# Conditioned transformer block with attention, state-space mixing and squared-ReLU feed-forward

A Trainium2 kernel in Tile, and a series of changes to it. Each change is traced through the code, then its result is given.

Each GEMM streams fp32 weight tiles by DMA into `wraw`, and `split` turns each into a `hi` tile (ScalarE copy) and a `lo` tile (VectorE subtraction), so TensorE sums hi-hi, hi-lo and lo-hi products in PSUM. `gemm_t`, `gemm_d` and `gemm_n` each hold four one-bank accumulators that the caller evacuates. Side work (modulation vectors, attention, the state-space scan, activations) sits in lanes, and `step()` pops jobs from every lane at its rate after each weight unit. Large intermediates share named one-slot tags such as `S3`, `S4` and `X16`. Tile derives the semaphores from the traced accesses, and `issue_after` adds order on one engine.

## The kernel

This version passes the check below. Parts that the changes do not touch are left out, as marked.

~~~python
import math
from contextlib import ExitStack, nullcontext
import numpy as np
import concourse.bacc as bacc
import concourse.bass as bass
import concourse.tile as tile
from concourse import mybir
from concourse.bass_utils import run_bass_kernel_spmd as _run
from concourse.masks import make_identity
F32 = mybir.dt.float32
F32R = mybir.dt.float32r
I32 = mybir.dt.int32
AF = mybir.ActivationFunctionType
OP = mybir.AluOpType
AX = mybir.AxisListType
P = 128
S = 256
D = 2048
KT = D // P
DFF = 8192
H = 8
EPS = 1e-6
NEG = -1e30
MAGIC = 12582912.0
# ... lines 25 to 32 left out
GELU_A = math.sqrt(0.044715)
GELU_B = math.sqrt(2.0 / math.pi)
VL = 383
OFF = 300
HOT = 4000
OF1 = 3000
SR1 = .27
SR2 = 1.4
SC = 1.0
NS = 2
SL = 18
R1 = .92
R2 = .56
R3 = .0
R4 = .5
RS0 = .6
RS1 = .3
RS2 = .3
GR = (4, 6, 6)
RAT = 1.5
RSS = .43
RPA = .95
RWO = .6
RM = 1.05
NP = 4
TW = 3
TF = 3
def _bucket_onehot():
    d = np.arange(256)
    nf = np.maximum(d, 1).astype(np.float32)
    large = 16 + (np.log(nf / np.float32(16)) / np.float32(math.log(8.0)) * np.float32(16)).astype(np.int32)
    b = np.where(d < 16, d, np.minimum(large, 31))
    oh = np.zeros((32, VL), np.float32)
    oh[b, 255 - d] = 1.0
    return oh
class Kern:
    def __init__(self, ctx, tc, a, out):
        self.tc, self.nc, self.a, self.out = tc, tc.nc, a, out
        e = ctx.enter_context
        self.cp = e(tc.tile_pool(name="cp", bufs=1))
        self.big = e(tc.tile_pool(name="big", bufs=1))
        self.wp = e(tc.tile_pool(name="wp", bufs=3))
        self.ps = e(tc.tile_pool(name="ps", bufs=1, space=bass.MemoryType.PSUM))
        self.dr = e(tc.tile_pool(name="dr", bufs=1, space=bass.MemoryType.DRAM))
        self.lanes = {}
        self.early = True
        self.last = self.gate = self.hgate = self.agate = None
        self.gates = []
        self.done = []
        self.want = lambda kt: None
    def hot(self):
        return self.tc.high_priority(offset=HOT)
    def bank(self, name):
        return self.ps.tile([P, 512], F32, name=name, tag="mm", bufs=5)
    def aux(self, name):
        return self.ps.tile([P, 512], F32, name=name, tag="ax", bufs=3)
    def tmp(self, name):
        return self.bank(name) if self.early else self.aux(name)
    def slot(self, tag, shape, dt=F32, name=None):
        return self.big.tile(shape, dt, name=name or tag, tag=tag, bufs=1)
    def after(self, ins=None):
        return self.tc.issue_after(ins.ins) if ins else nullcontext()
    def pin(self, ins):
        return self.tc.keep_in_program_order(ins)
    def idle(self, n):
        o = self.aux("unread")[:, 0:S]
        for _ in range(n):
            with self.after(self.adac):
                self.nc.tensor.matmul(o, self.whi[:, 0:P], self.whi[:, 0:S], start=True, stop=True)
    def lane(self, name, jobs, rate, credit=0.0):
        self.lanes[name] = [list(jobs), rate, credit]
    def pace(self, name, rate):
        self.lanes[name][1] = rate
    def step(self):
        for ln in self.lanes.values():
            ln[2] = min(ln[2] + ln[1], 3.0)
            while ln[0] and ln[2] >= 1.0:
                ln[2] -= 1.0
                ln[0].pop(0)()
    def flush(self, *names):
        for n in names or list(self.lanes):
            while self.lanes[n][0]:
                self.lanes[n][0].pop(0)()
    def load(self, src, kt, c0):
        w = self.wp.tile([P, 1024], F32, name="wraw", tag="wraw", bufs=7)
        if isinstance(kt, list):
            rows = src[kt[0] * P:(kt[0] + 2) * P, c0:c0 + 512].rearrange("(k p) c -> p k c", p=P)
            self.last = self.nc.sync.dma_start(w.rearrange("p (k c) -> p k c", k=2), rows)
        else:
            self.last = self.nc.sync.dma_start(w, src[kt * P:(kt + 1) * P, c0:c0 + 1024])
        return w
    def split(self, hi, lo, src):
        with self.after(self.hgate):
            h = self.nc.scalar.copy(hi, src)
        with self.after(self.gate):
            s = self.nc.vector.tensor_sub(lo, src, hi.bitcast(F32))
        self.done.append((s, h))
        return s
    def stream(self, src, kts, c0, homes=()):
        homes = list(homes)
        for kt in kts:
            with self.tc.high_priority(offset=OFF):
                w = self.load(src, kt, c0)
                if homes:
                    hi, lo = homes.pop(0)
                else:
                    hi = self.wp.tile([P, 1024], F32R, name="whi", tag="whi", bufs=4)
                    lo = self.wp.tile([P, 1024], F32R, name="wlo", tag="wlo", bufs=4)
                self.gate, self.hgate = self.gates.pop(0) if self.gates else (None, None)
                self.split(hi, lo, w)
                self.gate = self.hgate = None
            if not isinstance(kt, list):
                self.want(kt)
            yield kt, hi, lo
            self.step()
    def gemm_t(self, src, kts, c0, xh, xl, koff=0, mid={}, homes=()):
        nc = self.nc
        banks = [self.bank(f"pt{b}") for b in range(4)]
        n = len(kts)
        for i, (kt, hi, lo) in enumerate(self.stream(src, kts, c0, homes)):
            kx = kt - koff
            if i in mid:
                mid[i]()
            for blk in range(8):
                o = banks[blk // 2][:, (blk % 2) * S:(blk % 2 + 1) * S]
                c = slice(blk * P, (blk + 1) * P)
                st, sp = i == 0 and blk % 2 == 0, i == n - 1
                nc.tensor.matmul(o, hi[:, c], xh[:, kx, :], start=st, stop=False, skip_group_check=True)
                nc.tensor.matmul(o, hi[:, c], xl[:, kx, :], start=False, stop=False, skip_group_check=True)
                self.mm = nc.tensor.matmul(o, lo[:, c], xh[:, kx, :], start=False, stop=sp, skip_group_check=True)
                if blk == 3:
                    self.mid = self.mm
            self.whi = hi
        return banks
    def gemm_d(self, src, kts, c0, x2):
        nc = self.nc
        banks = [self.bank(f"pd{b}") for b in range(4)]
        pairs = self.pairs(list(kts))
        n = len(pairs)
        for i, (ks, hi, lo) in enumerate(self.stream(src, pairs, c0)):
            for blk in range(4):
                for k, kt in enumerate(ks):
                    c = slice(512 * k + blk * P, 512 * k + (blk + 1) * P)
                    nc.tensor.matmul(banks[blk], hi[:, c], x2[:, :, kt, :], start=i + k == 0, stop=False,
                                     skip_group_check=True)
                    self.mm = nc.tensor.matmul(banks[blk][:, S:2 * S], lo[:, c], x2[:, 0, kt, :], start=False,
                                               stop=i == n - 1 and k == 1, skip_group_check=True)
        return banks
    def gemm_n(self, src, kts, c0, xh, xl, koff=0, tail=1):
        nc = self.nc
        banks = [self.bank(f"pn{b}") for b in range(4)]
        n = len(kts)
        held, prev = [], None
        for i, unit in enumerate(self.stream(src, kts, c0)):
            u = (i,) + unit
            held.append(u)
            for t in range(2):
                if t and n - tail <= i < n - 1:
                    continue
                tk = slice(t * P, (t + 1) * P)
                for s in range(2):
                    o = banks[t * 2 + s]
                    c = slice(s * 512, (s + 1) * 512)
                    for q, kt, hi, lo in held if t else [u]:
                        kx = kt - koff
                        with self.after(prev if tail > 1 and i == n - 1 and t + s else None):
                            nc.tensor.matmul(o, xh[:, kx, tk], hi[:, c], start=q == 0, stop=False)
                            nc.tensor.matmul(o, xl[:, kx, tk], hi[:, c], start=False, stop=False)
                            self.mm = last = nc.tensor.matmul(o, xh[:, kx, tk], lo[:, c], start=False, stop=q == n - 1)
                    prev = last
                if t:
                    held = []
        return banks
    def ada_first(self, j, kt, done, home=None, gate=None):
# ... lines 207 to 209 left out
        def load(i):
            if home is None:
                w = st[i] = self.wp.tile([P, 1024], F32, name="wraw", tag="wraw", bufs=7)
            else:
                w = st[i] = home[i]
            with self.after(self.last):
                ld = nc.sync.dma_start(w, self.a["wan"][j, kt, i])
            if self.early or home is not None:
                self.last = ld
# ... lines 219 to 232 left out
        def fold(gate=None):
            pc = self.tmp("adac")
            with self.after(gate):
                self.adac = nc.tensor.matmul(pc[:, 0:1], st["acc"], self.ones[:, 0:1], start=True, stop=True)
            done(pc[:, 0:1])
        return ([(lambda i=i: load(i), lambda i=i: total(i)) for i in range(2)], fold, lambda: st["last"])
    def ada_job(self, vec, k0, n, done, ring=None):
        nc, v = self.nc, self.nc.vector
        pc = self.cp.tile([P, 2 * n], F32, name="pc", tag=f"pc{n}", bufs=3)
        st = {}
        def load(i):
            w = st[i] = ring.pop(0) if ring else self.wp.tile([P, 1024], F32, name="wraw", tag="wraw", bufs=7)
            r0 = vec * D + (k0 + i // 2) * P
            with self.after(self.last):
                ld = nc.sync.dma_start(w, self.a["wat"][r0:r0 + P, (i % 2) * 1024:(i % 2 + 1) * 1024])
            if self.early:
                self.last = ld
        def total(i):
            w = st.pop(i)
            with self.after(self.agate or (None if self.early else self.done[-1][0])):
                v.scalar_tensor_tensor(w, w, 1.0, self.cb[:, (i % 2) * 1024:(i % 2 + 1) * 1024], op0=OP.mult,
                                       op1=OP.mult, accum_out=pc[:, i:i + 1])
            if i == 2 * n - 1:
                s = self.cp.tile([P, n], F32, name="pcs", tag=f"pcs{n}", bufs=2)
                v.tensor_add(s, pc[:, 0::2], pc[:, 1::2])
                done(s)
        return [(lambda i=i: load(i), lambda i=i: total(i)) for i in range(2 * n)]
    def shift_job(self, row, wb):
        nc, v = self.nc, self.nc.vector
        st = {}
        def load(i):
            w = st[i] = self.wp.tile([P, 1024], F32, name="wraw", tag="wraw", bufs=7)
            with self.after(self.last):
                nc.sync.dma_start(w, self.a["w1t"][i])
# ... lines 267 to 274 left out
    def ada_wide(self, vec, k0, n, done, ring):
        nc, v = self.nc, self.nc.vector
        pc = self.cp.tile([P, n], F32, name="pw", tag=f"pw{n}", bufs=3)
        st = {}
        def load(i):
            w = st[i] = ring.pop(0)
            r0 = vec * D + (k0 + i) * P
            for h in range(2):
                with self.after(self.last):
                    nc.sync.dma_start(w[:, h * 1024:(h + 1) * 1024],
                                      self.a["wat"][r0:r0 + P, h * 1024:(h + 1) * 1024])
        def total(i):
            w = st.pop(i)
            with self.after(self.done[-1][0]):
                v.scalar_tensor_tensor(w, w, 1.0, self.cb, op0=OP.mult, op1=OP.mult, accum_out=pc[:, i:i + 1])
            if i == n - 1:
                done(pc)
        return [(lambda i=i: load(i), lambda i=i: total(i)) for i in range(n)]
    def ahead(self, units):
        def job(i):
            if i < len(units):
                units[i][0]()
            if i:
                units[i - 1][1]()
        return [lambda i=i: job(i) for i in range(len(units) + 1)]
    def ringed(self, units, free):
        loads = [u[0] for u in units if u[0]]
        free = dict(free)
        jobs = []
        def first():
            for i in free[None]:
                loads[i]()
        def job(n, total):
            total()
            for i in free.get(n, ()):
                loads[i]()
        jobs.append(first)
        n = 0
        for ld, total in units:
            if ld:
                jobs.append(lambda n=n, total=total: job(n, total))
                n += 1
            else:
                jobs.append(total)
        return jobs
    def ada_bcast(self, cols, dst, gate=None):
        p = self.aux("adab")
        for i in range(4):
            with self.after(gate):
                self.nc.tensor.matmul(p[:, i * P:(i + 1) * P], cols[:, i:i + 1].to_broadcast([P, P]), self.ident,
                                      start=True, stop=True)
        self.nc.scalar.copy(dst, p)
    def col(self, name, n):
        return self.cp.tile([P, n], F32, name=name, tag=name)
# ... lines 329 to 357 left out
    def load_x(self):
        self.x = self.slot("X16", [P, 2, D], name="x")
        def piece(t, c):
            with self.after(None if self.early else self.last):
                self.nc.sync.dma_start(self.x[:, t, c], self.a["x"][0, t * P:(t + 1) * P, c])
        return [lambda t=t, c=c: piece(t, slice(c, c + 1024)) for c in (0, 1024) for t in range(2)]
    def rstd(self, ss, n, name):
        nc = self.nc
        v = self.cp.tile([P, n], F32, name=name + "v", tag=name + "v")
        s = self.cp.tile([P, n], F32, name=name + "s", tag=name + "s")
        t = self.cp.tile([P, n], F32, name=name + "t", tag=name + "t")
        nc.vector.tensor_scalar(v, ss, 1.0 / D, EPS, op0=OP.mult, op1=OP.add)
        self.sq_last = nc.scalar.activation(s, v, AF.Sqrt)
        nc.vector.reciprocal(s, s)
        nc.vector.scalar_tensor_tensor(t, s, -0.5, s, op0=OP.mult, op1=OP.mult)
        nc.vector.tensor_mul(t, t, v)
        self.rs_last = nc.vector.scalar_tensor_tensor(s, t, 1.5, s, op0=OP.add, op1=OP.mult)
        return s
# ... lines 376 to 393 left out
    def scale1(self, k0, gate=None, n=2):
        x = self.x[:, k0:k0 + n, :]
        with self.after(gate):
            self.nc.vector.tensor_mul(x, x, self.R[:, None, :].to_broadcast([P, n, S]))
    def make_h1(self, k0, A, B, n=2):
        nc = self.nc
        h = self.big.tile([P, 2, S], F32, name="htmp", tag="htmp", bufs=1)
# ... lines 401 to 405 left out
    def bias_prep(self):
# ... lines 407 to 409 left out
        vec = self.cp.tile([P, 3, H], F32, name="bvec", tag="bvec")
        rb = self.cp.tile([32, H], F32, name="rb", tag="rb")
# ... lines 412 to 419 left out
    def bias_write(self):
# ... lines 421 to 424 left out
        row = self.dr.tile([1, 3 * P * H], F32, name="scr1")
        nc.gpsimd.dma_start(row[0].rearrange("(c p h) -> p c h", p=P, h=H), vec)
        self.scr = self.dr.tile([32, 3 * P * H], F32, name="scr")
# ... lines 428 to 457 left out
    def ssm_params(self):
# ... lines 459 to 494 left out
        AB = self.col("AB", 128)
        A = AB.rearrange("p (c k j) -> p c k j", c=2, k=2)
# ... lines 497 to 525 left out
    def ssm_load(self):
        self.spar = self.s4[:, 0:96]
        self.nc.gpsimd.dma_start(self.spar, self.a["spar"][:, 0:96])
        self.d2 = self.col("d2", 32)
        self.nc.gpsimd.dma_start(self.d2, self.a["spar"][:, 96:128])
# ... lines 531 to 537 left out
    def ssm_cc(self):
        self.drain(8)
        self.cc = self.slot("QT", [P, 2, 32, 4, 16], name="cc")
        for i in range(2):
            self.nc.scalar.activation(self.cc[:, i, :, 0, :], self.ct[:, i], AF.Copy, scale=1.0 - 2.0 * i)
    def cmul(self, orr, oi, ar, ai, xr, xi, neg=False):
        v = self.nc.vector
        n = int(np.prod(xr.shape[2:]))
# ... lines 546 to 557 left out
    def parts(self, build, part):
        ops = []
        def job(i):
            if i == 0:
                ops.extend(build(part))
            with self.after(self.done[-1][0]):
                for op in ops[2 * i:2 * i + 2]:
                    op()
        return [lambda i=i: job(i) for i in range(3)]
# ... lines 567 to 599 left out
        def diag():
            self.RT = self.slot("RT", [P, 32, 64], name="rt")
            with self.after(self.done[-1][0]):
                v.tensor_mul(self.RT, self.id2[:, None, :].to_broadcast([P, 32, 64]),
                             self.d2[:, :, None].to_broadcast([P, 32, 64]))
        def spread(b):
            nr = self.tt[:, b % 2].rearrange("p (i j s c) -> p i j s c", i=2, s=4, c=16)
            for i in range(2):
                nc.scalar.copy(nr[:, i], self.cmp[:, 2 + i, 8 * b:8 * b + 8, None, :].to_broadcast([P, 8, 4, 16]))
# ... lines 609 to 623 left out
        def first():
            diag()
            spread(0)
        def rest(b):
            if b < 3:
                spread(b + 1)
            block(b)
        return [first] + [lambda b=b: rest(b) for b in range(4)]
    def ssm_builds(self):
        return ([self.bias_prep, self.ssm_load_bc] + [lambda: None] * 3 + [self.bias_write]
                + sum([self.parts(self.ssm_build1, i) for i in range(4)], []) + [self.ssm_cc]
                + sum([self.parts(self.ssm_build3, i) for i in (0, 1)], [])
                + [lambda i=i, b=b: self.ssm_build2(i, b) for i in range(2) for b in range(4)] + self.ssm_build4())
    def pairs(self, kts):
        return [kts[i:i + 2] for i in range(0, len(kts), 2)]
    def make_h(self, x, kts, A, B, gate=None, to=None):
        nc = self.nc
        self.h_lo = []
        ah, al = to or (self.ah, self.al)
        for ks in self.pairs(kts):
            p = self.tmp("trh")
            for k, kt in enumerate(ks):
                for t in range(2):
                    with self.after(gate):
                        nc.tensor.transpose(p[:, k * S + t * P:k * S + (t + 1) * P],
                                            x[:, t, kt * P:(kt + 1) * P], self.ident)
            h = self.big.tile([P, 2, S], F32, name="htmp", tag="htmp", bufs=1)
            for k, kt in enumerate(ks):
                if B is None:
                    nc.scalar.activation(h[:, k, :], p[:, k * S:(k + 1) * S], AF.Copy, scale=A[:, kt:kt + 1])
                else:
                    nc.scalar.activation(h[:, k, :], p[:, k * S:(k + 1) * S], AF.Identity,
                                         scale=A[:, kt:kt + 1], bias=B[:, kt:kt + 1])
            o = slice(ks[0], ks[-1] + 1)
            self.h_lo.append(self.split(ah[:, o, :], al[:, o, :], h[:, 0:len(ks), :]))
    def attn1(self, h):
# ... lines 660 to 668 left out
        st = self.cp.tile([P, 6], F32, name="ast", tag="ast", bufs=2)
# ... lines 670 to 692 left out
    def attn_jobs(self):
        def job(*fs):
            def run():
                for f, h in fs:
                    f(h)
            return run
# ... lines 699 to 711 left out
    def hop_in(self):
        self.U2 = self.slot("S4", [P, 4, 512], name="u2")
        self.hop(False, self.nc.gpsimd)
    def hop_out(self):
        self.yT = self.slot("S3", [P, 4, 8, 64], name="yT")
        self.hop(True, self.nc.gpsimd)
    def ssm_start(self):
        self.rw = self.slot("SV", [P, 4, 512], name="rw")
        self.sri = self.slot("S3", [P, 2, 2, 512], name="sri")
        self.tbl = self.slot("T", [P, 2, 2, 512], name="tbl")
        self.nc.vector.memset(self.sri.rearrange("p e i (j c) -> p (e i j) c", c=64)[:, :, 0:1], 0.0)
# ... lines 723 to 786 left out
    def ssm_gelu(self):
        nc, v = self.nc, self.nc.vector
        for h in range(4):
            y = self.U2[:, h, :]
            t = self.big.tile([P, 512], F32, name="gt", tag="htmp", bufs=1)
# ... lines 792 to 797 left out
    def body(self):
# ... lines 799 to 824 left out
        def fin_scale(vec, A, g, k0, n):
            s = slice(k0, k0 + n)
            def f(acc):
                v.tensor_add(A[:, s], acc, self.bada[vec][:, s])
                v.scalar_tensor_tensor(A[:, s], A[:, s], 1.0, g()[:, s], op0=OP.add, op1=OP.mult)
            return f
        def fin_shift(vec, B, k0, n):
            s = slice(k0, k0 + n)
            return lambda acc: v.tensor_add(B[:, s], acc, self.bada[vec][:, s])
        def mod1(k0, n, ring):
            return (self.ada_wide(1, k0, n, fin_scale(1, A1, lambda: self.gmix, k0, n), ring)
                    + self.ada_wide(0, k0, n, fin_shift(0, B1, k0, n), ring))
        def mod2(ch):
            return (self.ada_job(4, 4 * ch, 4, fin_scale(4, A2, lambda: self.gmlp, 4 * ch, 4))
                    + self.ada_job(3, 4 * ch, 4, fin_shift(3, B2, 4 * ch, 4)))
        groups = []
        for n in GR:
            groups.append((sum(GR[:len(groups)]), n))
        def modn(kt, home=None, gates=(None, None)):
            return (self.ada_first(1, kt, fin_scale(1, A1, lambda: self.gmix, kt, 1), home and home[0:2], gates[0]),
                    self.ada_first(0, kt, fin_shift(0, B1, kt, 1), home and home[2:4], gates[1]))
        def totals(parts):
            for units, fold, last in parts:
                for ld, tot in units:
                    tot()
            for units, fold, last in parts:
                fold(parts[1][2]())
# ... lines 852 to 871 left out
        def follow(kt):
            def f():
                with self.tc.high_priority(offset=OF1):
                    parts = modn(kt, homes[kt], (self.mid, self.mm))
                    for units, fold, last in parts:
                        for ld, tot in units:
                            ld()
                    self.scale1(kt, n=1)
                    totals(parts)
                    self.idle(8)
                    self.make_h1(kt, A1, B1, 1)
                    self.gates = [(None, self.acopy)] + ([(None, self.done[-1][1])] * 3 if kt == 3 else [])
            return f
        self.early = False
        self.qk = self.slot("S1", [P, 2, 8, S], name="qk")
        self.v = self.slot("SV", [P, 2, 1024], name="v")
        self.uT = self.slot("S3", [P, 4, 8, 64], name="uT")
        def qk_evac(i, banks, add):
            for b in range(4):
                d = self.qk[:, i, 2 * b:2 * b + 2, :]
                src = banks[b].rearrange("p (k s) -> p k s", s=S)
                if add:
                    v.tensor_add(d, d, src)
                else:
                    nc.scalar.copy(d, src)
        def v_evac(banks, add):
            for b in range(4):
                d = self.v[:, b // 2, (b % 2) * 512:(b % 2 + 1) * 512]
                if add:
                    v.tensor_add(d, d, banks[b])
                else:
                    nc.scalar.copy(d, banks[b])
        def u_evac(banks, add):
            for b in range(4):
                d = self.uT[:, :, 2 * b:2 * b + 2, :]
                src = banks[b].rearrange("p (k c s) -> p s k c", k=2, s=4)
                if add:
                    v.tensor_add(d, d, src)
                else:
                    nc.scalar.copy(d, src)
        gpart = {}
        def g_evac(banks, add):
            if add:
                self.ga = self.slot("X16", [P, KT, S], name="ga")
            else:
                gpart["p"] = self.slot("S4", [P, 8, S], name="gp")
            for b in range(4):
                s = slice(2 * b, 2 * b + 2)
                src = banks[b].rearrange("p (k s) -> p k s", s=S)
                if add:
                    v.tensor_add(self.ga[:, s, :], gpart["p"][:, s, :], src)
                else:
                    nc.scalar.copy(gpart["p"][:, s, :], src)
        g1t = {}
        def gcol(vec, ch, acc):
            s = self.cp.tile([P, 4], F32, name="gc", tag=f"gc{ch}", bufs=1)
            v.tensor_add(s, acc, self.bada[vec][:, 4 * ch:4 * ch + 4])
            return s
        def fin_g1(ch):
            def f(acc):
                g1t[ch] = gcol(2, ch, acc)
            return f
        def g1_row(ch):
            while ch not in g1t:
                self.lanes["ada"][0].pop(0)()
            if ch == 0:
                g1t["t"] = self.slot("S4", [P, D], name="g1b")
            self.ada_bcast(g1t[ch], g1t["t"][:, ch * 512:(ch + 1) * 512])
        late = self.ahead(mod2(0) + sum([self.ada_job(2, 4 * ch, 4, fin_g1(ch)) for ch in range(4)], [])
                          + mod2(1) + mod2(2) + mod2(3))
        def qkvu(which, g0, g1):
            kts = range(groups[g0][0], sum(groups[g1]))
            if which < 2:
                qk_evac(which, self.gemm_t(win, kts, 1024 + 1024 * which, self.ah, self.al), g0)
            elif which == 2:
                v_evac(self.gemm_n(win, kts, 3072, self.ah, self.al), g0)
            elif which == 4:
                g_evac(self.gemm_t(win, kts, 4096, self.ah, self.al), g0)
            else:
                u_evac(self.gemm_t(win, kts, 0, self.ah, self.al), g0)
        ready = [0, 2]
        def hjob(k0):
            def f():
                self.make_h1(k0, A1, B1)
                ready.append(k0)
                if k0 == 8:
                    self.lanes["ada"][1] = R2
                if k0 == 14:
                    self.lanes["ada"][1] = R3
                    self.lanes["ssm"][1] = SR2
            return f
        def want(kt):
            while kt // 2 >= len(ready):
                self.lanes["ada"][0].pop(0)()
        self.want = want
        nop = lambda: None
        units = []
        wide = [h[:, 2 * i:2 * i + 2, :].rearrange("p k c -> p (k c)") for h in (hv, hq) for i in range(2)]
        ring = wide * 3 + wide[2:4] * 6
        for k0 in range(4, KT, 2):
            units += mod1(k0, 2, ring) + [(None, hjob(k0))]
        free = {None: range(4)}
        free.update({i: (i + 4,) for i in range(8)})
        free.update({i: (i + 2,) for i in range(10, 22)})
        def drain(n):
            while len(ready) < n:
                self.lanes["ada"][0].pop(0)()
        self.drain = drain
        self.lane("second", [follow(kt) for kt in (1, 2, 3)], 1.0)
        self.lane("xr", [nop] * 3 + [lambda k0=k0: self.scale1(k0, self.done[-1][0]) for k0 in range(4, KT, 2)], .5)
        jobs = self.ringed(units, free)
        self.lane("ada", [nop] * 3 + jobs[0:1] + [nop] * 2 + jobs[1:] + late, R1)
        self.lane("ssm", [nop] * SL + self.ssm_builds(), 1.0)
        for u in ((0, 0, 0), (1, 0, 0), (2, 0, 0), (3, 0, 0), (4, 0, 1), (3, 1, 1), (2, 1, 1), (1, 1, 1), (0, 1, 2),
                  (4, 2, 2), (3, 2, 2)):
            qkvu(*u)
            if u == (4, 0, 1):
                self.lanes["ssm"][1] = SR1
        self.want = lambda kt: None
        self.hop_in()
        self.flush("ssm")
        self.lanes["ada"][1] = R4
        self.bias_load()
        qkvu(1, 2, 2)
        qkvu(2, 2, 2)
        ga = self.ga
        self.asc = ga[:, 8:14, :].rearrange("p k s -> p (k s)").rearrange("p (i n) -> p i n", i=2)
        self.yatt = self.slot("S5", [P, 8, S], name="yatt")
        gb = self.slot("S1", [P, KT, S], name="gb")
        tabs = {}
        def start():
            self.ssm_start()
            tabs[0] = self.ssm_table(0)
        def scan(b):
            self.ssm_scan(b)
# ... lines 1007 to 1013 left out
        bgl.append(self.hop_out)
        self.lane("m", self.attn_jobs() + [start], RAT, 1.0)
        self.lanes["ada"][1] = RS0
        def to_ssm():
            self.flush("m")
            self.lane("m", bgl, RSS)
            self.lanes["ada"][1] = RS1
        for i in range(1, 4):
            if i == 3:
                self.lanes["ada"][1] = RS2
            dst, c0 = ((ga, 4096), (ga, 5120), (gb, 6144), (gb, 7168))[i]
            banks = self.gemm_t(win, range(KT), c0, self.ah, self.al, mid={8: to_ssm} if i == 1 else {})
            for b in range(4):
                nc.scalar.copy(dst[:, (i % 2) * 8 + 2 * b:(i % 2) * 8 + 2 * b + 2, :],
                               banks[b].rearrange("p (k s) -> p k s", s=S))
        self.flush("m")
        self.lanes["ada"][1] = RS2
        def sig(t, q):
            d = t[:, 4 * q:4 * q + 4, :].rearrange("p k s -> p (k s)")
            with self.after(self.done[-1][1]):
                nc.scalar.activation(d, d, AF.Sigmoid)
        self.lane("sig", [lambda t=t, q=q: sig(t, q) for t in (gb, ga) for q in range(4)], 1.0)
        yh = self.slot("SV", [P, 8, S], F32R, name="yh")
        yl = self.slot("T", [P, 8, S], F32R, name="yl")
        for k in range(4):
            self.split(yh[:, 2 * k:2 * k + 2], yl[:, 2 * k:2 * k + 2], self.yatt[:, 2 * k:2 * k + 2])
        def proj_attn(cg):
            banks = self.gemm_t(a["w_proj_attn"][0], range(8), cg * 1024, yh, yl)
            for b in range(4):
                d = gb[:, cg * 8 + 2 * b:cg * 8 + 2 * b + 2, :].rearrange("p k s -> p (k s)")
                v.tensor_mul(d, d, banks[b])
        proj_attn(0)
        self.lanes["ada"][1] = RPA
        yy = self.slot("VT", [P, 2, 8, S], F32R, name="yy")
        yT = self.yT.rearrange("p s k c -> p k s c")
# ... lines 1049 to 1052 left out
        self.gate = self.hgate = None
        banks = self.gemm_t(a["w_glu"][0], range(8), 0, yy[:, 0], yy[:, 1])
        gg = self.slot("QT", [P, 2, 8, S], F32R, name="gg")
        sg = self.slot("S5", [P, 4, 2, S], name="sg")
        for b in range(4):
            t = sg[:, b]
            for k in range(2):
                nc.scalar.activation(t[:, k], banks[b][:, k * S:(k + 1) * S], AF.Sigmoid,
                                     bias=self.bglu[:, 2 * b + k:2 * b + k + 1])
            s = slice(2 * b, 2 * b + 2)
            v.tensor_mul(sc4(t), sc4(t), yT[:, s])
            self.split(gg[:, 0, s], gg[:, 1, s], t)
        proj_attn(1)
        m2 = self.slot("A2", [P, 2, KT, S], F32R, name="mh")
        mh, ml = m2[:, 0], m2[:, 1]
        for cg in range(2):
            banks = self.gemm_t(a["w_proj_ssm"][0], range(8), cg * 1024, gg[:, 0], gg[:, 1])
            for b in range(4):
                s = slice(cg * 8 + 2 * b, cg * 8 + 2 * b + 2)
                d = ga[:, s, :]
                dk = d.rearrange("p k (c s) -> p k s c", s=4)
                v.tensor_mul(dk, dk, banks[b].rearrange("p (k s c) -> p k s c", k=2, s=4))
                v.tensor_add(d, d, gb[:, s, :])
                self.split(mh[:, s], ml[:, s], d)
        self.lane("x", self.load_x(), .25, -.5)
        self.lane("g1", [lambda ch=ch: g1_row(ch) for ch in range(4)], .25)
        self.lanes["ada"][1] = RWO
        x1 = self.x
        xs = self.slot("S1", [P, 2, D], name="xs")
        sq = self.col("sq", 8)
        for cg in range(2):
            if cg:
                self.pin(nc.scalar.activation(self.col("dum1", 1), self.eps, AF.Sqrt))
                hp = self.slot("T", [P, 2, 4, S], F32R, name="hp")
                self.lane("hp", [lambda k0=k0: self.make_h(x1, range(k0, k0 + 2), A2, None, self.mm, (hp[:, 0], hp[:, 1]))
                                 for k0 in (0, 2)], .25)
                self.lane("pace", [lambda: self.pace("ada", .8)] + [nop] * 9 + [lambda: self.pace("ada", .2)], 1.0)
            banks = self.gemm_n(a["w_out"][0], range(KT), cg * 1024, mh, ml, tail=TW if cg else 1)
            self.flush("x", "g1")
            if cg:
                self.flush("hp")
            with self.hot():
                for b in range(4):
                    t, c = b // 2, slice(cg * 1024 + (b % 2) * 512, cg * 1024 + (b % 2) * 512 + 512)
                    tmp = xs[:, t, c]
                    self.pin(v.tensor_mul(tmp, banks[b], g1t["t"][:, c]))
# ... lines 1099 to 1123 left out
        def h_first():
            with self.hot():
                self.make_h(xs, range(0, 4), A2, B2, self.mm)
                hs["h0"] = self.h_lo[-1]
# ... lines 1128 to 1139 left out
        g2d = self.dr.tile([1, D], F32, name="g2d")
        def fin_g2(ch):
            def f(acc):
                row = g2d[0, ch * 512:(ch + 1) * 512]
                nc.gpsimd.dma_start(row.rearrange("(k p) -> p k", p=P), gcol(5, ch, acc))
                if ch == 3:
                    nc.gpsimd.dma_start(g2b, g2d.to_broadcast([P, D]))
            return f
# ... lines 1148 to 1150 left out
        def square(g, f, t, b):
            last = self.done[-1][1]
            for k in range(2):
                q = t[:, b, k * S:(k + 1) * S]
                if g:
                    q = t[:, b] if k == 0 else None
                if q is not None:
                    with self.after(last):
                        nc.scalar.activation(q, q, AF.Relu, bias=0.0 if g else wb[:, 2 * b + k:2 * b + k + 1])
            nc.scalar.activation(t[:, b], t[:, b], AF.Square)
            self.split(f[:, 0, 2 * b:2 * b + 2].rearrange("p k s -> p (k s)"),
                       f[:, 1, 2 * b:2 * b + 2].rearrange("p k s -> p (k s)"), t[:, b])
        self.lane("act", [], 1.0)
        def ff1(g, k0=0, part=None):
            f = self.slot(("VT", "QT")[(1 - g if g < 2 else g) % 2], [P, 2, 8, S], F32R, name="ff")
            ffs[g] = f
            t = part if part is not None else self.slot(("T", "SV")[g % 2], [P, 4, 512], name="fr")
            for h in range(2):
                banks = self.gemm_d(w1, range(k0, KT), g * 1024 + 512 * h, a2)
                for b in range(4):
                    q = t[:, 2 * h + b // 2, (b % 2) * S:(b % 2 + 1) * S]
                    if part is not None:
                        v.tensor_add(q, q, banks[b][:, 0:S])
                        v.tensor_add(q, q, banks[b][:, S:2 * S])
                    else:
                        nc.scalar.copy(q, banks[b][:, S:2 * S])
                        v.tensor_add(q, q, banks[b][:, 0:S])
                self.flush("act")
                self.lane("act", [nop, nop] + [lambda b=b: square(g, f, t, b) for b in (2 * h, 2 * h + 1)], 1.0)
        fq = self.col("fq", 8)
        def final(t):
            with self.tc.high_priority(offset=(2 - t) * HOT):
                fs = self.col(f"fs{t}", 1)
                v.reduce_sum(fs, fq[:, 4 * t:4 * t + 4], axis=AX.X)
                rf = self.rstd(fs, 1, f"r3{t}")
                for c in (2, 0, 3, 1):
                    cc = slice(c * 512, (c + 1) * 512)
                    o = x1[:, t, cc]
                    if c < 2:
                        nc.scalar.activation(o, o, AF.Copy, scale=rf)
                    else:
                        v.scalar_tensor_tensor(o, o, rf, gfb[:, cc], op0=OP.mult, op1=OP.mult)
                    nc.sync.dma_start(self.out[0, t * P:(t + 1) * P, cc], o)
        def ff2(g):
            if g == 7:
                self.flush("act")
            f = ffs.pop(g)
            for cg in range(2):
                banks = self.gemm_n(w2, range(8 * g, 8 * g + 8), cg * 1024, f[:, 0], f[:, 1], koff=8 * g,
                                    tail=TF if g == 7 and cg else 1)
                for b in range(4):
                    t, c = b // 2, slice(cg * 1024 + (b % 2) * 512, cg * 1024 + (b % 2) * 512 + 512)
                    d = acc[:, t, c]
                    if g == 1:
                        nc.scalar.copy(d, banks[b])
                    elif g < 7:
                        v.tensor_add(d, d, banks[b])
                        if g == 6:
                            v.tensor_mul(d, d, g2b[:, c])
                            v.tensor_add(x1[:, t, c], x1[:, t, c], d)
                    else:
                        with self.hot():
                            v.tensor_mul(d, banks[b], g2b[:, c])
                            v.tensor_add(x1[:, t, c], x1[:, t, c], d)
                            nc.scalar.activation(d, x1[:, t, c], AF.Square,
                                                 accum_out=fq[:, t * 4 + cg * 2 + b % 2:t * 4 + cg * 2 + b % 2 + 1])
                        if cg == 0:
                            v.tensor_mul(x1[:, t, c], x1[:, t, c], gfb[:, c])
                        elif b % 2:
                            final(t)
        parts = []
        self.lanes["ada"][1] = 0.0
        for g in range(NP):
            part = self.slot(("S4", "T", "SV", "S5")[g], [P, 4, 512], name="part")
            if g:
                banks = self.gemm_t(w1, range(0, 8), g * 1024, self.ah, self.al)
            else:
                wh, wl = [self.slot(n, [P, 4, 1024], F32R, name="wf") for n in ("VT", "QT")]
                banks = self.gemm_t(w1, range(0, 4), 0, hp[:, 0], hp[:, 1], mid={2: h_first, 3: h_second},
                                    homes=[(wh[:, k, :], wl[:, k, :]) for k in range(4)])
            for b in range(4):
                if g:
                    nc.scalar.copy(part[:, b, :], banks[b])
                else:
                    with self.after(hs["h0"]):
# ... lines 1236 to 1239 left out
            if g == 0:
                self.lanes["ada"][1] = RM
                self.agate = None
            if g == 1:
# ... lines 1244 to 1246 left out
        self.flush()
        self.lane("shift", self.ahead(self.shift_job(b2r, wb)), .34)
        for c in (2, 3):
            self.make_h(xs, range(4 * c, 4 * c + 4), A2, B2)
        self.lane("ada", late2, 0.3)
        acc = None
        for i, g in enumerate((1, 0, 2, 3, 4, 5, 6, 7)):
            if g < NP:
                ff1(g, 8 if g else 4, parts[g])
            else:
                ff1(g)
            if i == 0:
                continue
            if i == 1:
                acc = self.slot("S1", [P, 2, D], name="y2")
            if g == 3:
                gfb = self.slot("S5", [P, D], name="gfb")
                nc.gpsimd.dma_start(gfb, a["norm_final_g"].rearrange("(o d) -> o d", o=1).to_broadcast([P, D]))
            if g == 6:
                self.flush()
            ff2((1, 0, 2, 3, 4, 5, 6)[i - 1])
        with self.after(self.done[-1][1]):
            nc.scalar.activation(self.col("dum2", 1), self.eps, AF.Sqrt)
        ff2(7)
_INS = ["x", "c", "rel_bias", "w_in", "w_glu", "w_proj_ssm", "w_proj_attn", "w_out", "w_ff1", "w_ff2", "norm_final_g"]
def _layouts(i):
    f = lambda n: np.asarray(i[n])[0]
    cols = [f("norm_mix_g").reshape(16, P), f("norm_mlp_g").reshape(16, P), f("b_glu").reshape(8, P),
            f("b_ada").reshape(96, P)]
    rep2 = lambda z: np.repeat(z.reshape(32, 2), 64, axis=1)
    d = np.broadcast_to(f("ssm_d").reshape(32, 2, 1, 16), (32, 2, 4, 16)).reshape(32, P)
    spar = [f("ssm_a_re").reshape(32, P), f("ssm_a_im").reshape(32, P), rep2(f("ssm_log_dt")), d]
# ... lines 1279 to 1287 left out
def kernel(**inputs):
# ... lines 1289 to 1293 left out
    for name, arr in host.items():
        arrays[f"in_{name}_dram"] = arr
        aps[name] = nc.dram_tensor(f"in_{name}_dram", arr.shape, mybir.dt.from_np(arr.dtype),
                                   kind="ExternalInput").ap()
    out = nc.dram_tensor("out_0_dram", (1, S, D), F32, kind="ExternalOutput").ap()
# ... lines 1299 to 1303 left out
~~~

## The check

Each version is built for the chip and then run in the instruction-level simulator with its race detector on. The run must end, and the outputs must be finite and agree with the reference within bounds. A version can fail by a data race (a PSUM bank conflict among them), a semaphore race, a deadlock, NaN or inf, wrong values, a read of memory that it has not written, or a refusal by the build. The simulator fills memory that was never written with NaN and refuses most reads of bytes that still belong to an earlier tile. Tile gives a tile its slot at its first write; tiles of one tag take their slots in the order in which the code first writes them, while other ready work may be reordered; a deadlock over slots is found when the kernel is built.

## Change 1, to the kernel above

~~~diff
--- before.py
+++ after.py
@@ -51,12 +51,12 @@
 GR = (4, 6, 6)
 RAT = 1.5
 RSS = .43
-RPA = .95
+RPA = .88
 RWO = .6
 RM = 1.05
 NP = 4
 TW = 3
-TF = 3
+TF = 6
 def _bucket_onehot():
     d = np.arange(256)
     nf = np.maximum(d, 1).astype(np.float32)
~~~

The change raises `TF` from 3 to 6, so the last `gemm_n` defers more of its `t = 1` matmuls, and lowers `RPA` from .95 to .88. Two things are to be checked: whether the four `whi` and four `wlo` slots suffice for all units waiting in `held`, and whether `ada` jobs at the lower rate still write each `g1t` column before `g1_row` reads it.

In `ff2(7)` with `cg` 1, `gemm_n` runs with n = 8 and `tail` = 6. `if t and n - tail <= i < n - 1:` skips the `t = 1` matmuls for i = 2 to 6, and `held` was emptied at i = 1, so it collects units 2 to 7: six units. `stream` takes their tiles from `tag="whi"` and `tag="wlo"`, `bufs=4` each. Units 2, 3, 4 and 5 fill `whi`. Unit 6's first write, `h = self.nc.scalar.copy(hi, src)`, needs a fifth slot.

Unit 2's slot frees only after its `t = 1` matmuls. At i = 7 these stand under `self.after(prev ...)`, behind the `t = 0`, `s = 1` matmuls of unit 7. Those read unit 7's `hi`, which is written after unit 6's. Unit 6 waits for unit 2, unit 2 for unit 7, unit 7 for unit 6. `wlo` is short too, but `lo` is computed from `hi`, so `whi` stops first.

For the rate, `g1_row` loops `while ch not in g1t:` and pops `ada` jobs itself, so RPA .88 is harmless. The slots close a circle.

Verdict: it deadlocks.

Result: the version deadlocked.

~~~text
DeadlockException: Deadlock detected!
Tile whi_13855 (needed by I-13857, InstTensorCopy from kernel.py::126) is waiting for a slot of tag 'whi' (without tag= or offset=, a tile's tag is its name) of pool 'wp' (bufs=4); all of that tag's slots are held by whi_13807, whi_13819, whi_13831, whi_13843.
If the tiles on a line above must be live at the same time, raise bufs= for their tag or give some of them another tag.
  line 1299, in kernel: with tile.TileContext(nc, schedule_with_timeline_sim=True) as tc, ExitStack() as ctx:
~~~

## Change 2, to the kernel above

~~~diff
--- before.py
+++ after.py
@@ -40,18 +40,19 @@
 SR2 = 1.4
 SC = 1.0
 NS = 2
-SL = 18
-R1 = .92
+SL = 21
+R1 = .76
 R2 = .56
 R3 = .0
 R4 = .5
 RS0 = .6
 RS1 = .3
 RS2 = .3
+RS3 = .7
 GR = (4, 6, 6)
 RAT = 1.5
 RSS = .43
-RPA = .95
+RPA = .75
 RWO = .6
 RM = 1.05
 NP = 4
@@ -78,12 +79,20 @@
         self.early = True
         self.last = self.gate = self.hgate = self.agate = None
         self.gates = []
+        self.turn = None
         self.done = []
         self.want = lambda kt: None
     def hot(self):
         return self.tc.high_priority(offset=HOT)
     def bank(self, name):
         return self.ps.tile([P, 512], F32, name=name, tag="mm", bufs=5)
+    def four(self, name):
+        if self.turn is None:
+            return [self.bank(f"{name}{b}") for b in range(4)]
+        self.turn = not self.turn
+        if self.turn:
+            return [self.bank(f"{name}{b}") for b in range(4)]
+        return [self.bank(f"{name}0")] + [self.aux(f"{name}{b}") for b in range(1, 4)]
     def aux(self, name):
         return self.ps.tile([P, 512], F32, name=name, tag="ax", bufs=3)
     def tmp(self, name):
@@ -147,7 +156,7 @@
             self.step()
     def gemm_t(self, src, kts, c0, xh, xl, koff=0, mid={}, homes=()):
         nc = self.nc
-        banks = [self.bank(f"pt{b}") for b in range(4)]
+        banks = self.four("pt")
         n = len(kts)
         for i, (kt, hi, lo) in enumerate(self.stream(src, kts, c0, homes)):
             kx = kt - koff
@@ -166,7 +175,7 @@
         return banks
     def gemm_d(self, src, kts, c0, x2):
         nc = self.nc
-        banks = [self.bank(f"pd{b}") for b in range(4)]
+        banks = self.four("pd")
         pairs = self.pairs(list(kts))
         n = len(pairs)
         for i, (ks, hi, lo) in enumerate(self.stream(src, pairs, c0)):
@@ -180,7 +189,7 @@
         return banks
     def gemm_n(self, src, kts, c0, xh, xl, koff=0, tail=1):
         nc = self.nc
-        banks = [self.bank(f"pn{b}") for b in range(4)]
+        banks = self.four("pn")
         n = len(kts)
         held, prev = [], None
         for i, unit in enumerate(self.stream(src, kts, c0)):
@@ -911,17 +920,24 @@
                     nc.scalar.copy(d, src)
         gpart = {}
         def g_evac(banks, add):
-            if add:
-                self.ga = self.slot("X16", [P, KT, S], name="ga")
-            else:
+            if not add:
                 gpart["p"] = self.slot("S4", [P, 8, S], name="gp")
             for b in range(4):
                 s = slice(2 * b, 2 * b + 2)
                 src = banks[b].rearrange("p (k s) -> p k s", s=S)
                 if add:
-                    v.tensor_add(self.ga[:, s, :], gpart["p"][:, s, :], src)
+                    v.tensor_add(self.ga[:, 8 + 2 * b:10 + 2 * b, :], gpart["p"][:, s, :], src)
                 else:
                     nc.scalar.copy(gpart["p"][:, s, :], src)
+        def g2_evac(banks, add):
+            self.drain(4)
+            for b in range(4):
+                d = self.ga[:, 2 * b:2 * b + 2, :]
+                src = banks[b].rearrange("p (k s) -> p k s", s=S)
+                if add:
+                    v.tensor_add(d, d, src)
+                else:
+                    nc.scalar.copy(d, src)
         g1t = {}
         def gcol(vec, ch, acc):
             s = self.cp.tile([P, 4], F32, name="gc", tag=f"gc{ch}", bufs=1)
@@ -939,7 +955,7 @@
             self.ada_bcast(g1t[ch], g1t["t"][:, ch * 512:(ch + 1) * 512])
         late = self.ahead(mod2(0) + sum([self.ada_job(2, 4 * ch, 4, fin_g1(ch)) for ch in range(4)], [])
                           + mod2(1) + mod2(2) + mod2(3))
-        def qkvu(which, g0, g1):
+        def qkvu(which, g0, g1, mid={}):
             kts = range(groups[g0][0], sum(groups[g1]))
             if which < 2:
                 qk_evac(which, self.gemm_t(win, kts, 1024 + 1024 * which, self.ah, self.al), g0)
@@ -947,6 +963,8 @@
                 v_evac(self.gemm_n(win, kts, 3072, self.ah, self.al), g0)
             elif which == 4:
                 g_evac(self.gemm_t(win, kts, 4096, self.ah, self.al), g0)
+            elif which == 5:
+                g2_evac(self.gemm_t(win, kts, 5120, self.ah, self.al, mid=mid), g0)
             else:
                 u_evac(self.gemm_t(win, kts, 0, self.ah, self.al), g0)
         ready = [0, 2]
@@ -977,12 +995,13 @@
             while len(ready) < n:
                 self.lanes["ada"][0].pop(0)()
         self.drain = drain
+        self.ga = self.x
         self.lane("second", [follow(kt) for kt in (1, 2, 3)], 1.0)
         self.lane("xr", [nop] * 3 + [lambda k0=k0: self.scale1(k0, self.done[-1][0]) for k0 in range(4, KT, 2)], .5)
         jobs = self.ringed(units, free)
         self.lane("ada", [nop] * 3 + jobs[0:1] + [nop] * 2 + jobs[1:] + late, R1)
         self.lane("ssm", [nop] * SL + self.ssm_builds(), 1.0)
-        for u in ((0, 0, 0), (1, 0, 0), (2, 0, 0), (3, 0, 0), (4, 0, 1), (3, 1, 1), (2, 1, 1), (1, 1, 1), (0, 1, 2),
+        for u in ((0, 0, 0), (1, 0, 0), (2, 0, 0), (3, 0, 0), (5, 0, 0), (4, 0, 1), (3, 1, 1), (2, 1, 1), (1, 1, 1), (0, 1, 2),
                   (4, 2, 2), (3, 2, 2)):
             qkvu(*u)
             if u == (4, 0, 1):
@@ -1032,7 +1051,7 @@
             d = t[:, 4 * q:4 * q + 4, :].rearrange("p k s -> p (k s)")
             with self.after(self.done[-1][1]):
                 nc.scalar.activation(d, d, AF.Sigmoid)
-        self.lane("sig", [lambda t=t, q=q: sig(t, q) for t in (gb, ga) for q in range(4)], 1.0)
+        self.lane("sig", [lambda t=t, q=q: sig(t, q) for t, q in [(gb, q) for q in range(4)] + [(ga, q) for q in (2, 3, 0, 1)]], 1.0)
         yh = self.slot("SV", [P, 8, S], F32R, name="yh")
         yl = self.slot("T", [P, 8, S], F32R, name="yl")
         for k in range(4):
@@ -1069,7 +1088,7 @@
             banks = self.gemm_t(a["w_proj_ssm"][0], range(8), cg * 1024, gg[:, 0], gg[:, 1])
             for b in range(4):
                 s = slice(cg * 8 + 2 * b, cg * 8 + 2 * b + 2)
-                d = ga[:, s, :]
+                d = ga[:, 8 - 8 * cg + 2 * b:10 - 8 * cg + 2 * b, :]
                 dk = d.rearrange("p k (c s) -> p k s c", s=4)
                 v.tensor_mul(dk, dk, banks[b].rearrange("p (k s c) -> p k s c", k=2, s=4))
                 v.tensor_add(d, d, gb[:, s, :])
@@ -1250,6 +1269,7 @@
             self.make_h(xs, range(4 * c, 4 * c + 4), A2, B2)
         self.lane("ada", late2, 0.3)
         acc = None
+        self.turn = False
         for i, g in enumerate((1, 0, 2, 3, 4, 5, 6, 7)):
             if g < NP:
                 ff1(g, 8 if g else 4, parts[g])
~~~

The change places `ga` on `x`, adds an early pass `(5, 0, 0)` with `g2_evac`, swaps the halves of `ga`, retunes lanes and alternates PSUM tags through `four`. Two things are to be checked: whether `make_h1` has read `x` blocks 0 to 7 before `g2_evac` writes them, and whether each half of `ga` holds its complete gate, untouched by `asc` and the later gate loop, when `sig` reads it.

`ready` starts as `[0, 2]`, and `g2_evac` begins with `self.drain(4)`, which pops `ada` jobs until `hjob` has appended 4 and 6, each after its `make_h1`. Blocks 1 to 3 are made by `follow` during pass (0, 0, 0), whose first unit already multiplies with block 0. The reads of blocks 0 to 7 are therefore traced before `nc.scalar.copy(d, src)`, and Tile orders the overwrite.

Pass (4, 2, 2) completes the 4096 gate in `self.ga[:, 8 + 2 * b:10 + 2 * b, :]`, blocks 8 to 15. Pass (5, 0, 0) copies k-tiles 0 to 3 of the 5120 gate into blocks 0 to 7. `asc` still lies on `ga[:, 8:14, :]`, and the gate loop is unchanged: at i = 1 it computes 5120 over all 16 k-tiles and copies to `(i % 2) * 8 + 2 * b`, blocks 8 to 15. The 4096 gate is gone, whatever `asc` did before.

`sig` then takes 5120 in blocks 8 to 15 and a 4-of-16 partial sum in blocks 0 to 7. The `w_proj_ssm` loop multiplies cg 0 by the first and cg 1 by the second: finite, but wrong gates.

Verdict: it gives wrong values.

Result: the version gave wrong values.

~~~text
output 0 (1, 256, 2048): relative error 3.758e-01 (under 2e-2 is asked for); farthest at (0, 47, 719): -10.30065631866455 for 23.29510498046875
~~~

## Change 3, to the kernel above

~~~diff
--- before.py
+++ after.py
@@ -48,10 +48,11 @@
 RS0 = .6
 RS1 = .3
 RS2 = .3
+RS3 = .7
 GR = (4, 6, 6)
 RAT = 1.5
 RSS = .43
-RPA = .95
+RPA = .88
 RWO = .6
 RM = 1.05
 NP = 4
@@ -78,12 +79,20 @@
         self.early = True
         self.last = self.gate = self.hgate = self.agate = None
         self.gates = []
+        self.turn = None
         self.done = []
         self.want = lambda kt: None
     def hot(self):
         return self.tc.high_priority(offset=HOT)
     def bank(self, name):
         return self.ps.tile([P, 512], F32, name=name, tag="mm", bufs=5)
+    def four(self, name):
+        if self.turn is None:
+            return [self.bank(f"{name}{b}") for b in range(4)]
+        self.turn = not self.turn
+        if self.turn:
+            return [self.bank(f"{name}{b}") for b in range(4)]
+        return [self.bank(f"{name}0")] + [self.aux(f"{name}{b}") for b in range(1, 4)]
     def aux(self, name):
         return self.ps.tile([P, 512], F32, name=name, tag="ax", bufs=3)
     def tmp(self, name):
@@ -147,7 +156,7 @@
             self.step()
     def gemm_t(self, src, kts, c0, xh, xl, koff=0, mid={}, homes=()):
         nc = self.nc
-        banks = [self.bank(f"pt{b}") for b in range(4)]
+        banks = self.four("pt")
         n = len(kts)
         for i, (kt, hi, lo) in enumerate(self.stream(src, kts, c0, homes)):
             kx = kt - koff
@@ -166,7 +175,7 @@
         return banks
     def gemm_d(self, src, kts, c0, x2):
         nc = self.nc
-        banks = [self.bank(f"pd{b}") for b in range(4)]
+        banks = self.four("pd")
         pairs = self.pairs(list(kts))
         n = len(pairs)
         for i, (ks, hi, lo) in enumerate(self.stream(src, pairs, c0)):
@@ -180,7 +189,7 @@
         return banks
     def gemm_n(self, src, kts, c0, xh, xl, koff=0, tail=1):
         nc = self.nc
-        banks = [self.bank(f"pn{b}") for b in range(4)]
+        banks = self.four("pn")
         n = len(kts)
         held, prev = [], None
         for i, unit in enumerate(self.stream(src, kts, c0)):
@@ -1027,7 +1036,7 @@
                 nc.scalar.copy(dst[:, (i % 2) * 8 + 2 * b:(i % 2) * 8 + 2 * b + 2, :],
                                banks[b].rearrange("p (k s) -> p k s", s=S))
         self.flush("m")
-        self.lanes["ada"][1] = RS2
+        self.lanes["ada"][1] = RS3
         def sig(t, q):
             d = t[:, 4 * q:4 * q + 4, :].rearrange("p k s -> p (k s)")
             with self.after(self.done[-1][1]):
@@ -1250,6 +1259,7 @@
             self.make_h(xs, range(4 * c, 4 * c + 4), A2, B2)
         self.lane("ada", late2, 0.3)
         acc = None
+        self.turn = False
         for i, g in enumerate((1, 0, 2, 3, 4, 5, 6, 7)):
             if g < NP:
                 ff1(g, 8 if g else 4, parts[g])
~~~

The change adds `four`, which in the final feed-forward loop alternates a GEMM's accumulators between `mm` banks alone and one `mm` plus three `ax` banks, adds `RS3` and lowers `RPA`. Two things are to be checked: whether no other `ax` tile must be written while a GEMM holds all three, and whether the re-paced `ada` jobs finish each `g1t` and `A2` column before its reader.

In the final loop `four` flips `self.turn` for each GEMM: four `mm` tiles, then one `mm` and three `ax`. With `bufs=5` and `bufs=3`, two neighbours hold eight [P, 512] F32 tiles, one bank each, the eight banks that the Trainium skill's PSUM page gives. The `trh` tiles of `make_h` for c = 2 and 3 are requested before `self.turn = False` and freed by their own activations. `square`, `ada_job` and the printed part of `shift_job` request no PSUM. The three `ax` tiles are freed by the copies, adds and, in `ff2(7)`, multiplies after their GEMM, which read no later `ax` tile, so waits run one way.

In `late`, `mod2(0)` has 16 units and the `g1t` jobs 32, so job 49 completes `g1t[3]`. Rate .7 adds 3.2 jobs over the eight steps of `proj_attn(0)`; .88 removes 2.24 over the next 32. The queue is never behind its former pace, and `g1_row` pops `while ch not in g1t:` anyway. `A2[:, 0:4]` comes from `mod2(0)`, ahead of `self.flush("x", "g1")` and lane `hp`; `self.flush()` precedes c = 2 and 3.

Verdict: it passes the check.

Result: the version passed the check.

## Change 4, on top of change 3

~~~diff
--- before.py
+++ after.py
@@ -57,7 +57,7 @@
 RM = 1.05
 NP = 4
 TW = 3
-TF = 3
+TF = 6
 def _bucket_onehot():
     d = np.arange(256)
     nf = np.maximum(d, 1).astype(np.float32)
@@ -142,8 +142,9 @@
         for kt in kts:
             with self.tc.high_priority(offset=OFF):
                 w = self.load(src, kt, c0)
-                if homes:
-                    hi, lo = homes.pop(0)
+                home = homes.pop(0) if homes else None
+                if home:
+                    hi, lo = home
                 else:
                     hi = self.wp.tile([P, 1024], F32R, name="whi", tag="whi", bufs=4)
                     lo = self.wp.tile([P, 1024], F32R, name="wlo", tag="wlo", bufs=4)
@@ -187,12 +188,12 @@
                     self.mm = nc.tensor.matmul(banks[blk][:, S:2 * S], lo[:, c], x2[:, 0, kt, :], start=False,
                                                stop=i == n - 1 and k == 1, skip_group_check=True)
         return banks
-    def gemm_n(self, src, kts, c0, xh, xl, koff=0, tail=1):
+    def gemm_n(self, src, kts, c0, xh, xl, koff=0, tail=1, homes=()):
         nc = self.nc
         banks = self.four("pn")
         n = len(kts)
         held, prev = [], None
-        for i, unit in enumerate(self.stream(src, kts, c0)):
+        for i, unit in enumerate(self.stream(src, kts, c0, homes)):
             u = (i,) + unit
             held.append(u)
             for t in range(2):
@@ -1186,20 +1187,70 @@
                         v.tensor_add(q, q, banks[b][:, 0:S])
                 self.flush("act")
                 self.lane("act", [nop, nop] + [lambda b=b: square(g, f, t, b) for b in (2 * h, 2 * h + 1)], 1.0)
-        fq = self.col("fq", 8)
+        fq = self.col("fq", 10)
+        chain = {}
+        def put(q, ins):
+            chain[q] = ins
+            return ins
         def final(t):
-            with self.tc.high_priority(offset=(2 - t) * HOT):
-                fs = self.col(f"fs{t}", 1)
-                v.reduce_sum(fs, fq[:, 4 * t:4 * t + 4], axis=AX.X)
-                rf = self.rstd(fs, 1, f"r3{t}")
-                for c in (2, 0, 3, 1):
-                    cc = slice(c * 512, (c + 1) * 512)
-                    o = x1[:, t, cc]
-                    if c < 2:
-                        nc.scalar.activation(o, o, AF.Copy, scale=rf)
-                    else:
-                        v.scalar_tensor_tensor(o, o, rf, gfb[:, cc], op0=OP.mult, op1=OP.mult)
-                    nc.sync.dma_start(self.out[0, t * P:(t + 1) * P, cc], o)
+            q = fq[:, 5 * t:5 * t + 5]
+            n = 3 + t
+            fs, fv, s, u = [self.col(f"f{z}{t}", 1) for z in "svru"]
+            with self.after(chain["v"]):
+                v.reduce_sum(fs, q[:, 0:n], axis=AX.X)
+                put("v", v.tensor_scalar(fs, fs, 1.0 / D, EPS, op0=OP.mult, op1=OP.add))
+            with self.after(chain["a"]):
+                nc.scalar.activation(s, q[:, n:n + 1], AF.Sqrt, scale=1.0 / D, bias=fs)
+            with self.after(chain["v"]):
+                v.scalar_tensor_tensor(fv, q[:, n:n + 1], 1.0 / D, fs, op0=OP.mult, op1=OP.add)
+                v.reciprocal(s, s)
+                v.scalar_tensor_tensor(u, s, -0.5, s, op0=OP.mult, op1=OP.mult)
+                v.tensor_mul(u, u, fv)
+                put("v", v.scalar_tensor_tensor(s, u, 1.5, s, op0=OP.add, op1=OP.mult))
+            for c in (3, 0, 2, 1):
+                cc = slice(c * 512, (c + 1) * 512)
+                o = x1[:, t, cc]
+                if c < 2:
+                    with self.after(chain["a"]):
+                        put("a", nc.scalar.activation(o, o, AF.Copy, scale=s))
+                else:
+                    with self.after(chain["v"]):
+                        if c == 3 or t == 0:
+                            put("v", v.scalar_tensor_tensor(o, o, s, gfb[:, cc], op0=OP.mult, op1=OP.mult))
+                        else:
+                            put("v", v.tensor_scalar(o, o, s, None, op0=OP.mult))
+                e = nc.scalar if t and c == 1 else nc.sync
+                with self.after(chain["a"] if t and c == 1 else None):
+                    e.dma_start(self.out[0, t * P:(t + 1) * P, cc], o)
+        def last_unit(f):
+            for cg in range(2):
+                homes = ()
+                if cg:
+                    wt = self.slot("A2", [P, 2, 4, 1024], F32R, name="wt")
+                    homes = [None] * 4 + [(wt[:, 0, k], wt[:, 1, k]) for k in range(4)]
+                banks = self.gemm_n(w2, range(56, 64), cg * 1024, f[:, 0], f[:, 1], koff=56,
+                                    tail=TF if cg else 1, homes=homes)
+                for b in range(4):
+                    t = b // 2
+                    pieces = [(0, 256), (256, 512)] if cg and b == 3 else [(0, 512)]
+                    for i, (c0, c1) in enumerate(pieces):
+                        c = slice(cg * 1024 + (b % 2) * 512 + c0, cg * 1024 + (b % 2) * 512 + c1)
+                        d = acc[:, t, c]
+                        k = 5 * t + 2 * cg + b % 2 + i
+                        with self.hot():
+                            with self.after(chain["v"] if cg and b else None):
+                                v.tensor_mul(d, banks[b][:, c0:c1], g2b[:, c])
+                                put("v", v.tensor_add(x1[:, t, c], x1[:, t, c], d))
+                            with self.after(chain["a"] if cg and b else None):
+                                put("a", nc.scalar.activation(d, x1[:, t, c], AF.Square, accum_out=fq[:, k:k + 1]))
+                    if cg == 0:
+                        v.tensor_mul(x1[:, t, c], x1[:, t, c], gfb[:, c])
+                    elif b == 2:
+                        with self.hot(), self.after(chain["v"]):
+                            put("v", v.tensor_mul(x1[:, t, c], x1[:, t, c], gfb[:, c]))
+                    if cg and b % 2:
+                        with self.hot():
+                            final(t)
         def ff2(g):
             if g == 7:
                 self.flush("act")
@@ -1217,16 +1268,6 @@
                         if g == 6:
                             v.tensor_mul(d, d, g2b[:, c])
                             v.tensor_add(x1[:, t, c], x1[:, t, c], d)
-                    else:
-                        with self.hot():
-                            v.tensor_mul(d, banks[b], g2b[:, c])
-                            v.tensor_add(x1[:, t, c], x1[:, t, c], d)
-                            nc.scalar.activation(d, x1[:, t, c], AF.Square,
-                                                 accum_out=fq[:, t * 4 + cg * 2 + b % 2:t * 4 + cg * 2 + b % 2 + 1])
-                        if cg == 0:
-                            v.tensor_mul(x1[:, t, c], x1[:, t, c], gfb[:, c])
-                        elif b % 2:
-                            final(t)
         parts = []
         self.lanes["ada"][1] = 0.0
         for g in range(NP):
~~~

The change sets `TF` to 6, gives `gemm_n` a `homes` argument, and moves the last unit's evacuation from `ff2` into `last_unit`, with a rewritten `final`. Two things are to be checked: whether the `gemm_n` that runs for unit 7 has enough `hi` and `lo` buffers for all units in `held`, and whether the call `ff2(7)` leads to `final`, so that `self.out` is written.

For unit 7, `ff2` calls `gemm_n` with `tail=TF if g == 7 and cg else 1` and no `homes`; the eight home tiles of `wt` belong to `last_unit`. With `cg` 1, n = 8 and `tail` = 6, the `t = 1` matmuls are skipped for i = 2 to 6. `held` was emptied at i = 1 and must keep units 2 to 7. `home` is None each time, so every unit takes from `tag="whi"`, `bufs=4`. Units 2 to 5 fill it, and unit 6's `self.nc.scalar.copy(hi, src)` needs a fifth slot.

Unit 2 releases its slot after its `t = 1` matmuls. `self.after(prev ...)` puts these behind the `t = 0`, `s = 1` matmuls of unit 7, whose `hi` is written after unit 6's. Units 6, 2 and 7 wait on each other in a ring.

As to `final`, the body of `ff2` does not call `last_unit`: for g = 7 it runs the GEMM, and both branches over `b` are false. `self.out` would stay unwritten along this path. That second fault comes later, because the ring over slots is found while the kernel is built.

Verdict: it deadlocks.

Result: the version deadlocked.

~~~text
DeadlockException: Deadlock detected!
Tile whi_13839 (needed by I-13841, InstTensorCopy from kernel.py::135) is waiting for a slot of tag 'whi' (without tag= or offset=, a tile's tag is its name) of pool 'wp' (bufs=4); all of that tag's slots are held by whi_13791, whi_13803, whi_13815, whi_13827.
If the tiles on a line above must be live at the same time, raise bufs= for their tag or give some of them another tag.
  line 1350, in kernel: with tile.TileContext(nc, schedule_with_timeline_sim=True) as tc, ExitStack() as ctx:
~~~

## Change 5, on top of change 3

~~~diff
--- before.py
+++ after.py
@@ -40,8 +40,8 @@
 SR2 = 1.4
 SC = 1.0
 NS = 2
-SL = 18
-R1 = .92
+SL = 21
+R1 = .76
 R2 = .56
 R3 = .0
 R4 = .5
@@ -52,7 +52,7 @@
 GR = (4, 6, 6)
 RAT = 1.5
 RSS = .43
-RPA = .88
+RPA = .75
 RWO = .6
 RM = 1.05
 NP = 4
@@ -920,17 +920,24 @@
                     nc.scalar.copy(d, src)
         gpart = {}
         def g_evac(banks, add):
-            if add:
-                self.ga = self.slot("X16", [P, KT, S], name="ga")
-            else:
+            if not add:
                 gpart["p"] = self.slot("S4", [P, 8, S], name="gp")
             for b in range(4):
                 s = slice(2 * b, 2 * b + 2)
                 src = banks[b].rearrange("p (k s) -> p k s", s=S)
                 if add:
-                    v.tensor_add(self.ga[:, s, :], gpart["p"][:, s, :], src)
+                    v.tensor_add(self.ga[:, 8 + 2 * b:10 + 2 * b, :], gpart["p"][:, s, :], src)
                 else:
                     nc.scalar.copy(gpart["p"][:, s, :], src)
+        def g2_evac(banks, add):
+            self.drain(4)
+            for b in range(4):
+                d = self.ga[:, 2 * b:2 * b + 2, :]
+                src = banks[b].rearrange("p (k s) -> p k s", s=S)
+                if add:
+                    v.tensor_add(d, d, src)
+                else:
+                    nc.scalar.copy(d, src)
         g1t = {}
         def gcol(vec, ch, acc):
             s = self.cp.tile([P, 4], F32, name="gc", tag=f"gc{ch}", bufs=1)
@@ -948,7 +955,7 @@
             self.ada_bcast(g1t[ch], g1t["t"][:, ch * 512:(ch + 1) * 512])
         late = self.ahead(mod2(0) + sum([self.ada_job(2, 4 * ch, 4, fin_g1(ch)) for ch in range(4)], [])
                           + mod2(1) + mod2(2) + mod2(3))
-        def qkvu(which, g0, g1):
+        def qkvu(which, g0, g1, mid={}):
             kts = range(groups[g0][0], sum(groups[g1]))
             if which < 2:
                 qk_evac(which, self.gemm_t(win, kts, 1024 + 1024 * which, self.ah, self.al), g0)
@@ -956,6 +963,8 @@
                 v_evac(self.gemm_n(win, kts, 3072, self.ah, self.al), g0)
             elif which == 4:
                 g_evac(self.gemm_t(win, kts, 4096, self.ah, self.al), g0)
+            elif which == 5:
+                g2_evac(self.gemm_t(win, kts, 5120, self.ah, self.al, mid=mid), g0)
             else:
                 u_evac(self.gemm_t(win, kts, 0, self.ah, self.al), g0)
         ready = [0, 2]
@@ -986,12 +995,13 @@
             while len(ready) < n:
                 self.lanes["ada"][0].pop(0)()
         self.drain = drain
+        self.ga = self.x
         self.lane("second", [follow(kt) for kt in (1, 2, 3)], 1.0)
         self.lane("xr", [nop] * 3 + [lambda k0=k0: self.scale1(k0, self.done[-1][0]) for k0 in range(4, KT, 2)], .5)
         jobs = self.ringed(units, free)
         self.lane("ada", [nop] * 3 + jobs[0:1] + [nop] * 2 + jobs[1:] + late, R1)
         self.lane("ssm", [nop] * SL + self.ssm_builds(), 1.0)
-        for u in ((0, 0, 0), (1, 0, 0), (2, 0, 0), (3, 0, 0), (4, 0, 1), (3, 1, 1), (2, 1, 1), (1, 1, 1), (0, 1, 2),
+        for u in ((0, 0, 0), (1, 0, 0), (2, 0, 0), (3, 0, 0), (5, 0, 0), (4, 0, 1), (3, 1, 1), (2, 1, 1), (1, 1, 1), (0, 1, 2),
                   (4, 2, 2), (3, 2, 2)):
             qkvu(*u)
             if u == (4, 0, 1):
@@ -1004,7 +1014,7 @@
         qkvu(1, 2, 2)
         qkvu(2, 2, 2)
         ga = self.ga
-        self.asc = ga[:, 8:14, :].rearrange("p k s -> p (k s)").rearrange("p (i n) -> p i n", i=2)
+        self.asc = self.slot("S3", [P, 2, 768], name="asc")
         self.yatt = self.slot("S5", [P, 8, S], name="yatt")
         gb = self.slot("S1", [P, KT, S], name="gb")
         tabs = {}
@@ -1027,13 +1037,13 @@
             self.flush("m")
             self.lane("m", bgl, RSS)
             self.lanes["ada"][1] = RS1
-        for i in range(1, 4):
-            if i == 3:
+        qkvu(5, 1, 2, {8: to_ssm})
+        for i in range(2):
+            if i:
                 self.lanes["ada"][1] = RS2
-            dst, c0 = ((ga, 4096), (ga, 5120), (gb, 6144), (gb, 7168))[i]
-            banks = self.gemm_t(win, range(KT), c0, self.ah, self.al, mid={8: to_ssm} if i == 1 else {})
+            banks = self.gemm_t(win, range(KT), 6144 + 1024 * i, self.ah, self.al)
             for b in range(4):
-                nc.scalar.copy(dst[:, (i % 2) * 8 + 2 * b:(i % 2) * 8 + 2 * b + 2, :],
+                nc.scalar.copy(gb[:, i * 8 + 2 * b:i * 8 + 2 * b + 2, :],
                                banks[b].rearrange("p (k s) -> p k s", s=S))
         self.flush("m")
         self.lanes["ada"][1] = RS3
@@ -1041,7 +1051,7 @@
             d = t[:, 4 * q:4 * q + 4, :].rearrange("p k s -> p (k s)")
             with self.after(self.done[-1][1]):
                 nc.scalar.activation(d, d, AF.Sigmoid)
-        self.lane("sig", [lambda t=t, q=q: sig(t, q) for t in (gb, ga) for q in range(4)], 1.0)
+        self.lane("sig", [lambda t=t, q=q: sig(t, q) for t, q in [(gb, q) for q in range(4)] + [(ga, q) for q in (2, 3, 0, 1)]], 1.0)
         yh = self.slot("SV", [P, 8, S], F32R, name="yh")
         yl = self.slot("T", [P, 8, S], F32R, name="yl")
         for k in range(4):
@@ -1078,7 +1088,7 @@
             banks = self.gemm_t(a["w_proj_ssm"][0], range(8), cg * 1024, gg[:, 0], gg[:, 1])
             for b in range(4):
                 s = slice(cg * 8 + 2 * b, cg * 8 + 2 * b + 2)
-                d = ga[:, s, :]
+                d = ga[:, 8 - 8 * cg + 2 * b:10 - 8 * cg + 2 * b, :]
                 dk = d.rearrange("p k (c s) -> p k s c", s=4)
                 v.tensor_mul(dk, dk, banks[b].rearrange("p (k s c) -> p k s c", k=2, s=4))
                 v.tensor_add(d, d, gb[:, s, :])
~~~

The change builds `ga` in place on `x`, splits the 5120 gate into an early pass and a later one through `g2_evac`, moves `asc` to `S3`, and retunes lanes. Two things are to be checked: whether `make_h1` has read each `x` block before `g2_evac` or `g_evac` overwrites it, and whether `asc` occupies `S3` only after `uT` is read and before `sri` is written.

`self.ga = self.x` makes both names one tile, so Tile orders a traced read before a later write. Pass (5, 0, 0) ends after 20 steps, and `scale1(4)` and `scale1(6)` ran at steps 8 and 10. At `R1` .76, 15 `ada` jobs have run; `hjob(4)` is the 11th, and `self.drain(4)` pops the 16th, `hjob(6)`. `follow` made blocks 1 to 3 in the first pass, whose first unit used block 0. Blocks 0 to 7 are then free. `g_evac` adds into blocks 8 to 15 after (4, 2, 2), where `want(15)` requires eight entries in `ready`, hence `make_h1(14)`. `qkvu(5, 1, 2, {8: to_ssm})` adds k-tiles 4 to 15 to blocks 0 to 7.

`uT` gets its last write in (3, 2, 2), and `self.hop_in()` is called before `asc` is created. Lane `m` queues `self.attn_jobs()` ahead of `start`, whose `ssm_start` first writes `sri`. In the version it starts from, gate copies overwrote `asc` after `to_ssm` flushed that lane, so its uses come before those copies; the lines are left out, but the name places them in `self.attn_jobs()`. `S3` passes from `uT` to `asc` to `sri`, and 2 × 768 floats fit its 2048. Where the retuned `ada` lane runs late, `want`, `drain` and `g1_row` pop the jobs that they need.

Verdict: it passes the check.

Result: the version passed the check.
